# A change to a kernel

A Trainium2 kernel in raw Bass. Each change is traced through the code before it is run; then its result is given, and at the end why.

## The inputs

From the reference program:

~~~python
D_MODEL = 1024
BATCH = 1
SEQ = 1024
DEPTH = 2
DEC_BATCH = 8
DEC_SEQ = 8
PAST_LEN = 1024
PAGE_SIZE = 128
N_HEADS = 16
QK_NOPE = 64
QK_ROPE = 32
V_HEAD = 64
Q_LORA = 512
KV_LORA = 256
ROPE_THETA = 10000.0
ATTN_SCALE = (QK_NOPE + QK_ROPE) ** -0.5
Q_BLOCK = 128
POOL_WINDOWS = (2, 4, 8, 16)
N_GROUPS = 4
GROUP_W = D_MODEL // N_GROUPS
POOL_BUF = 16 - 1
D_FF = 2816
CONV_W = 3
CONV_BUF = CONV_W - 1
N_MIXERS = 2
N_MLA_LAYERS = (DEPTH + 1) // 2
N_POOL_LAYERS = DEPTH // 2
EPS = 1e-6
kernel_name = 'hybrid_mla_pool_convffn_step'
~~~

## The kernel

This version passes the check below. Parts that the changes do not touch are left out, as marked.

~~~python
import numpy as np
import concourse.bass as bass
from concourse import mybir
from contextlib import ExitStack
F32 = mybir.dt.float32
F32R = mybir.dt.float32r
I32 = mybir.dt.int32
ALU = mybir.AluOpType
ACT = mybir.ActivationFunctionType
AX = mybir.AxisListType
P = 128
D_MODEL, SEQ, DEC_B, DEC_S = 1024, 1024, 8, 8
D_FF, CONV_W = 2816, 3
KT = D_MODEL // P
NS = DEC_B * DEC_S
NT = SEQ + NS
# ... lines 17 to 22 left out
SHIFT_MIX, SCALE_MIX, GATE_MIX, SHIFT_FFN, SCALE_FFN, GATE_FFN = range(0, SIX, KT)
# ... lines 24 to 27 left out
LATE_A_PAIR = 5
LATE_GROUP = 3
GROUPS_A_PAIR = 2
COND_AT = (LATE_GROUP - 1) * N_SEQ
class Norm:
    def __init__(self, k, name, src, sq, banks, root):
        self.src, self.sq, self.banks, self.root = src, sq, banks, root
        self.tiles = src.shape[1]
        self.slots = len(sq)
        s = lambda what: k.sem(f"{name}_{what}")
        self.squared, self.added, self.summed = s("squared"), s("added"), s("summed")
        self.logged, self.rooted = s("logged"), s("rooted")
        self.adds = self.tiles.bit_length() - 1
    def bank(self, c):
        return self.banks[min(c, len(self.banks) - 1)][:, 0:CHUNKS[c][1]]
    def act_squares(self, act, c, tiles=None):
# ... lines 44 to 66 left out
    def act_root(self, k, act, c):
        root = self.rooted_row(c)
        act.wait_ge(self.summed, c + 1)
        act.activation(root, self.bank(c), ACT.Ln, scale=1.0 / (self.tiles * P), bias=k.eps[:]).then_inc(self.logged, 1)
        act.wait_ge(self.logged, c + 1)
        act.activation(root, root, ACT.Exp, scale=-0.5).then_inc(self.rooted, 1)
class Kernel:
    def __init__(self, nc, ctx, io):
        self.nc, self.ctx, self.io, self.sems = nc, ctx, io, []
        self.x = self.sbuf(ctx, "x", [P, KT, NT])
        self.ada = self.sbuf(ctx, "ada", [P, 2, SIX, N_SEQ])
        self.eps = self.sbuf(ctx, "eps", [P, 1])
        self.psum = ctx.enter_context(nc.psum_tensor("psum", [P, 8, 512], F32))
        self.banks = [self.psum[:, i, :] for i in range(8)]
# ... lines 81 to 87 left out
    def sbuf(self, ctx, name, shape, dt=F32):
        return ctx.enter_context(self.nc.sbuf_tensor(name, shape, dt))
    def sem(self, name):
        self.sems.append(self.nc.alloc_semaphore(name=name))
        return self.sems[-1]
# ... lines 93 to 96 left out
def fold_gain(k, dve, layer, which):
    first, one = ((SCALE_MIX, 1.0), (GATE_MIX, 0.0), (SCALE_FFN, 1.0), (GATE_FFN, 0.0))[which]
    part = k.ada[:, layer, first:first + KT, :]
# ... lines 100 to 105 left out
HEADS, NOPE, ROPE, V_DIM = 16, 64, 32, 64
Q_LORA, KV_LORA = 512, 256
QT, LT = Q_LORA // P, KV_LORA // P
HP = HEADS // 2
QB = SEQ // P
PAGE, PAGES = 128, 8
PAST = PAGE * PAGES
N_POOL = 80
SCALE = float((NOPE + ROPE) ** -0.5)
NEG = -1e30
PAIR_W = 2 * QT * P + 2 * LT * P
# ... lines 117 to 122 stand in the diff
def entry_cols(c):
    n = CHUNKS[c][1]
    return (ENTRY_W - n, ENTRY_W) if c == LAST_CHUNK else (0, n)
def front_stage(k, m):
    nc, io = k.nc, k.io
    ROPE_UNIT = QT + LT
    ADA_SLOTS = 3
    with ExitStack() as own:
# ... lines 131 to 134 left out
        raw = [k.sbuf(own, f"proj_raw{s}", [P, UNITS * P]) for s in range(2)]
        w_hi = k.sbuf(own, "proj_w_hi", [P, KT, UNITS * P], F32R)
        w_lo = k.sbuf(own, "proj_w_lo", [P, KT, UNITS * P], F32R)
# ... lines 138 to 145 left out
        scaled_s = wuk_room[:, 0:KT * NS].rearrange("p (k t) -> p k t", k=KT)
# ... lines 147 to 159 left out
        shift, scale = k.ada[:, 0, SHIFT_MIX:SHIFT_MIX + KT, :], k.ada[:, 0, SCALE_MIX:SCALE_MIX + KT, :]
# ... lines 161 to 163 left out
        raw_in = [k.sem(f"proj_raw_in{s}") for s in range(2)]
# ... lines 165 to 181 left out
        def _(sp):
# ... lines 183 to 189 left out
            def load_raw(kt):
                if kt >= 2:
                    sp.wait_ge(w_lo_ready, kt - 1)
                sp.dma_start(raw[kt % 2][:], io["proj_w"][kt]).then_inc(raw_in[kt % 2], 16)
# ... lines 194 to 220 left out
        def _(act):
# ... lines 222 to 227 left out
            def copy_rows(u):
# ... lines 229 to 231 left out
                act.activation(rows[:, u % 2, :], ada_out, ACT.Copy).then_inc(rows_done, 1)
            def split(kt):
                act.wait_ge(raw_in[kt % 2], 16 * (kt // 2 + 1))
                act.activation(w_hi[:, kt, :], raw[kt % 2][:], ACT.Copy).then_inc(w_hi_ready, 1)
            def hi(c, kt):
# ... lines 237 to 245 left out
            def hi_samples():
                act.wait_ge(s_scaled, 3)
                act.activation(h_hi[:, :, MAXC:ENTRY_W], scaled_s, ACT.Copy).then_inc(s_hi, 1)
            def evacuate(j, c):
                t0, w = CHUNKS[c]
                dst = cq[:, j] if j < QT else m.ckv[:, j - QT]
# ... lines 252 to 256 left out
                act.activation(dst[:, t0:t0 + w], banks[j][:, 0:w], ACT.Copy).then_inc(evac_a, 1)
# ... lines 258 to 280 left out
            def cq_hi_chunk(c):
# ... lines 282 to 286 left out
                act.activation(m.cq_hi[:, :, t0:t0 + w], cq[:, :, t0:t0 + w], ACT.Copy).then_inc(cq_hi, 1)
# ... lines 288 to 350 left out
        def _(dve):
# ... lines 352 to 368 left out
            def split(kt):
                dve.wait_ge(w_hi_ready, kt + 1)
                dve.tensor_tensor(w_lo[:, kt, :], raw[kt % 2][:], w_hi[:, kt, :], ALU.subtract).then_inc(w_lo_ready, 1)
# ... lines 372 to 391 left out
            by_seq = lambda ap: ap[:, :, 1:].unsqueeze(3).to_broadcast([P, KT, DEC_B, DEC_S])
# ... lines 393 to 406 left out
            def q_chunk(c):
                t0, w = CHUNKS[c]
                dve.wait_ge(q_norm.rooted, c + 1)
                for t in range(QT):
                    part = cq[:, t, t0:t0 + w]
# ... lines 412 to 418 left out
            def kv_chunk(c):
                t0, w = CHUNKS[c]
                dve.wait_ge(kv_norm.rooted, c + 1)
                for t in range(LT):
                    part = m.ckv[:, t, t0:t0 + w]
                    dve.scalar_tensor_tensor(part, part, gain[:, t:t + 1], kv_norm.rooted_row(c), ALU.mult, ALU.mult)\
                       .then_inc(kv_scaled, 1)
            def turn_keys(c):
                t0, w = CHUNKS[c]
                bank = banks[ROPE_UNIT]
                cols = slice(t0, t0 + w)
# ... lines 430 to 587 left out
def mla_prompt_stage(k, m):
    nc, io = k.nc, k.io
    STEPS = 2 * QB
    with ExitStack() as own:
        raw = [m.first_pair, k.sbuf(own, "pair_raw1", [P, ODD_W])[:]]
# ... lines 593 to 611 left out
        raw_in = [k.sem(f"pair_raw_in{s}") for s in range(2)]
# ... lines 613 to 621 left out
        o_done = k.sem("o_done")
# ... lines 623 to 635 left out
        ROPE_JOBS = NC
# ... lines 637 to 690 left out
        def late_group(jj, b, n):
# ... lines 692 to 695 left out
            size = min(LATE_GROUP, LATE_A_PAIR - group * LATE_GROUP)
# ... lines 697 to 720 left out
        def _(act):
# ... lines 722 to 765 left out
            def copy_late(group):
                if group:
                    g, u, size = group
# ... lines 769 to 771 left out
            def pair(i, s, jj, b, first=False, last=False):
                hi, exp = (each_step(i, first, last, *x) for x in ((-1, first_half), (1, exps)))
# ... lines 774 to 783 left out
            act.activation(wq_hi[:], raw[0][:, KV_W:PAIR_W], ACT.Copy).then_inc(wq_hi_ready, 1)
# ... lines 785 to 794 left out
        def _(dve):
# ... lines 796 to 800 left out
            def split(i, s):
                dve.wait_ge(wq_hi_ready, i + 1)
                w = split_w(i)
                dve.tensor_tensor(wq_lo[:, 0:w], raw[s][:, KV_W:KV_W + w], wq_hi[:, 0:w], ALU.subtract).then_inc(wq_lo_ready, 1)
            def cross_rope(i, c):
                t0, w = CHUNKS[c]
                number = ROPE_JOBS * (i // 2) + c
                dve.wait_ge(job_a, jobs_before(i) + jobs(i).index(("r", c)) + 1)
                wait(dve, roped, number)
                for dst, src in ((slice(0, 64), slice(64, P)), (slice(64, P), slice(0, 64))):
                    dve.tensor_tensor(by_sin[dst, 0:w], rope[src, t0:t0 + w], rot[src, 1, t0:t0 + w], ALU.mult)                       .then_inc(crossed, 1)
            def place_rope_rows(i, part, s):
# ... lines 813 to 817 left out
                if i % 2 == 0:
                    for odd in range(2):
                        src = 64 * half + 32 * odd
                        dve.tensor_copy(m.qs[to:to + 32, 2 * (i + odd) + hh, :], rope[src:src + 32, SEQ:NT])                           .then_inc(rope_sampled, 1)
# ... lines 822 to 843 left out
            def second_half(N, i, n):
# ... lines 845 to 848 left out
                wait(dve, o_done, PAIRED * i + n // 2)
                dve.tensor_copy(prob_t[s][:, 512:w], turn_bank[:, 512:w]).then_inc(turned_d, 1)
            def attended(_, i, n):
# ... lines 852 to 854 left out
                dve.wait_ge(o_done, PAIRED * i + 4 * half + 4)
# ... lines 856 to 858 left out
            def take_late(group):
                if group:
                    g, u, size = group
                    tiles = bass.ds(2 * u + 2 * KT, 2 * size)
# ... lines 863 to 868 left out
            def pair(i, s, jj, b, first=False, last=False):
                most, norm, take, lo = (each_step(i, first, last, *x) for x in
# ... lines 871 to 896 left out
        def _(pool):
            for i in range(0, HP, 2):
                for c in range(NC):
                    t0, w = CHUNKS[c]
                    part = rope[:, t0:t0 + w]
                    number = ROPE_JOBS * (i // 2) + c
                    pool.wait_ge(crossed, 2 * number + 2)
                    pool.tensor_tensor(part, part, rot[:, 0, t0:t0 + w], ALU.mult).then_inc(by_cos, 1)
                    pool.wait_ge(by_cos, number + 1)
                    pool.tensor_tensor(part, part, by_sin[:, 0:w], ALU.add).then_inc(roped, 1)
        @block.tensor
        def _(pe):
# ... lines 909 to 966 left out
            def values(N, i, n, s):
# ... lines 968 to 978 left out
                last.then_inc(o_done, 1)
            def late_products(unit, group):
                if unit:
                    u, slot, turn = unit
                    g, row, size = group
# ... lines 984 to 993 left out
            def turn_late(group):
                if group:
                    g, _, size = group
# ... lines 997 to 1026 left out
def mla_sample_stage(k, m):
    nc, io = k.nc, k.io
    KEYS = PAST + NS
# ... lines 1030 to 1036 stand in the diff
        q_rot = k.sbuf(own, "q_rot", [P, DEC_B, P])
        cache = m.cache + [k.sbuf(own, f"cache{s}", [P, PAGES, CACHE_W]) for s in range(2, SLOTS)]
        new_rows = k.sbuf(own, "new_rows", [NS, KV_LORA])
        prob = [k.sbuf(own, f"sprob{s}", [P, KEYS]) for s in range(2)]
        prob_t = [k.sbuf(own, f"sprob_t{s}", [P, (PAGES + 1) * P]) for s in range(2)]
        stats = k.sbuf(own, "sstats", [P, 2, 3])
        o_lat_t = k.sbuf(own, "o_lat_t", [P, LT, HEADS, NS])
# ... lines 1044 to 1051 left out
        exp_done, sum_inv, normed = k.sem("sexp_done"), k.sem("ssum_inv"), k.sem("snormed")
        turned, turned_a, turned_d = k.sem("sturned"), k.sem("sturned_a"), k.sem("sturned_d")
# ... lines 1054 to 1059 stand in the diff
            sp.dma_start(smask[:], io["smask"]).then_inc(smask_in, 16)
            for b in range(2, DEC_B):
# ... lines 1062 to 1067 stand in the diff
        @block.scalar
        def _(act):
            act.wait_ge(ql_done, 1)
            for hh in range(2):
                for t in range(LT):
                    dst = q_lat[:, t].rearrange("p s (a h t) -> p s a h t", h=2, t=DEC_S)[:, :, :, hh, :]
                    src = k.banks[2 * hh + t].rearrange("p (a s t) -> p s a t", s=DEC_B, t=DEC_S)
                    act.activation(dst, src, ACT.Copy).then_inc(ql_out, 1)
            act.wait_ge(new_done, 1)
            act.activation(new_rows[:], new_bank[0:NS, 0:KV_LORA], ACT.Copy).then_inc(new_out, 1)
# ... lines 1078 to 1084 left out
            for b in range(DEC_B):
                act.wait_ge(turned, b + 1)
                wait(act, o_done, b - 1)
# ... lines 1088 to 1093 stand in the diff
                act.activation(o_lat_t[:, :, :, b * DEC_S:(b + 1) * DEC_S],
                               o_bank[:, 0:LT * P].rearrange("p (l h t) -> p l h t", h=HEADS, t=DEC_S), ACT.Copy)\
                   .then_inc(o_out, 1)
        @block.vector
        def _(dve):
            dve.memset(q_rot[:], 0.0).then_inc(zeroed, 1)
            dve.wait_ge(zeroed, 1)
            for hh, r in ((0, slice(64, P)), (1, slice(0, 64))):
                src = m.qs[r].rearrange("p (a h) (s t) -> p s a h t", h=2, t=DEC_S)[:, :, :, hh, :]
                dst = q_rot[r].rearrange("p s (a h t) -> p s a h t", h=2, t=DEC_S)[:, :, :, hh, :]
# ... lines 1104 to 1127 left out
            normalise(0)
            for b in range(DEC_B):
# ... lines 1130 to 1135 stand in the diff
            dve.wait_ge(final, 1)
            dve.tensor_copy(m.o[:, :, SEQ:NT], o_bank.rearrange("p (a n) -> p a n", n=NS)).then_inc(final_out, 1)
        @block.tensor
        def _(pe):
            for t in range(LT):
                for a in range(HP):
                    for hh in range(2):
                        r = slice(64 * hh, 64 * hh + 64)
# ... lines 1144 to 1151 left out
            def score(b):
                s = b % SLOTS
                if b >= 2:
                    pe.wait_ge(cache_in[s], 16 * PAGES * (b // SLOTS + (s >= 2)))
# ... lines 1156 to 1166 left out
                pe.matmul(new, q[LT], m.kr[:, SEQ:NT], start=False, stop=True).then_inc(s_done, 1)
            pe.wait_ge(rot_set, 1)
            score(0)
            for b in range(DEC_B):
# ... lines 1171 to 1188 left out
                last.then_inc(o_done, 1)
            pe.wait_ge(o_out, DEC_B)
# ... lines 1191 to 1197 left out
class Latents:
    def __init__(self, k, ctx):
        self.o = k.x
        self.first_pair = k.x[:, KT - 2:KT, :].rearrange("p k n -> p (k n)")[:, 0:PAIR_W]
        self.ckv = k.sbuf(ctx, "ckv", [P, LT, NT])
        self.kr = k.sbuf(ctx, "kr", [P, NT])
# ... lines 1204 to 1211 stand in the diff
    def load_cache(self, sp, io, b, dst, sem):
        size = P * CACHE_W
        pool_rows = io["cache"].rearrange("g p n -> (g p n)")
        at = [sp.snap(sp.value_load(self.table[0:1, b * PAGES + j:b * PAGES + j + 1], min_val=0, max_val=N_POOL - 1)
                      * size) for j in range(PAGES)]
        for j in range(PAGES):
            sp.dma_start(dst[:, j, :], pool_rows[bass.ds(at[j], size)].rearrange("(p n) -> p n", p=P)).then_inc(sem, 16)
def mla(k):
    with ExitStack() as own:
        m = Latents(k, own)
        with ExitStack() as latent:
            base = k.nc.sbuf_base
# ... lines 1224 to 1235 left out
WINDOWS = (2, 4, 8, 16)
BUF = max(WINDOWS) - 1
GT = KT // len(WINDOWS)
SW = BUF + DEC_S
T = NT // 4
HALF = 2 * T
SAMPLE_AT = HALF - NS
# ... lines 1243 to 1248 left out
OUT_UNITS = 2 * KT
G, U, D = range(3)
# ... lines 1251 to 1254 left out
def width(half, lc):
    return T - NS if half and lc else T
# ... lines 1257 to 1262 left out
class Plan:
    def __init__(self, norms, entries=(), windows=None, products=()):
        self.norms, self.entries = norms, entries
        self.windows, self.products = windows, products
# ... lines 1267 to 1285 left out
PAST_PUT, KEPT_PUT = 40, 70
SAMPLE_WINDOWS = [(0, 55, 56), (1, 57, 58), (2, 59, 61), (3, 62, 64)]
# ... lines 1288 to 1303 stand in the diff
        self.g_lo = sb("g_lo", [P, 3, HALF], F32R)
        self.taps = sb("taps", [P, 2, 2 * PAIRS, 4])
        self.state = sb("state", [P, 2 * PAIRS, 18])
        self.carry = sb("carry", [P, 2 * PAIRS, 2])
        self.sq = sb("sq", [P, 2, T])
        self.stat = sb("stat", [P, 2, 2, T])
        self.scaled = sb("scaled", [P, 2, T])
# ... lines 1311 to 1316 stand in the diff
        self.x_in = [sem(f"x_in{i}") for i in range(2)]
        self.const_in, self.state_in, self.state_out = sem("const_in"), sem("state_in"), sem("state_out")
        self.ones_set, self.zeroed = sem("ones_set"), sem("zeroed")
        self.hi_ready = sem("hi_ready")
        self.lo_ready = sem("lo_ready")
        self.o_hi_ready, self.o_lo_ready = sem("o_hi_ready"), sem("o_lo_ready")
# ... lines 1323 to 1342 left out
        self.pool_bank = k.banks[6:8]
# ... lines 1344 to 1350 stand in the diff
def by_seq(ap):
    return ap.rearrange("p k (s t) -> p k s t", t=DEC_S)
def for_seqs(ap):
# ... lines 1354 to 1360 stand in the diff
        self.sums_d, self.sums_p = sums[0:2], sums[2:4]
        at = 4 * n
        self.w = room[:, at:at + KT * GT * P].rearrange("p (k n) -> p k n", k=KT)
        at += KT * GT * P
        if half:
            n = KT * DEC_B * SW
            self.hs = room[:, at:at + n].rearrange("p (k s n) -> p k s n", k=KT, s=DEC_B)
            at += n
            packed = room[:, 2 * GT * self.span:2 * GT * self.span + KT * N_SEQ * BUF]
            self.past = packed[:, 0:KT * DEC_B * BUF].rearrange("p (k s n) -> p k s n", k=KT, s=DEC_B)
            self.kept = packed.rearrange("p (k s n) -> p k s n", k=KT, s=N_SEQ)
            self.tail = room[:, at:at + KT * BUF].rearrange("p (k n) -> p k n", k=KT)
            at += KT * BUF
            n = GT * DEC_B * SW
            self.sums_s = [room[:, at + i * n:at + (i + 1) * n].rearrange("p (k s n) -> p k s n", k=GT, s=DEC_B)
                           for i in range(2)]
# ... lines 1377 to 1380 left out
class Chain:
    def __init__(self, k, t, half, host, layer, gates, entries, plan, by_pool, earlier=None):
        self.k, self.t, self.half, self.host, self.plan, self.earlier = k, t, half, host, plan, earlier
        part = lambda l, first: k.ada[:, l, first:first + KT, :]
        self.gates = [part(l, first) for l, first in gates]
        self.scales = [part(l, first) for l, first, _ in entries]
        self.shifts = [part(l, first) for l, _, first in entries]
        self.by_pool = by_pool
        self.by_dve = [kt for kt in range(KT) if kt not in by_pool]
        base = lambda name: earlier.after[name] if earlier else 0
        names = ("ring", "norm", "exit", "exit_s", "entry", "entry_s", "low", "low_s", "by_dve", "by_pool",
                 "window_d", "window_p", "window_f", "product", "pool")
        self.at = {name: base(name) for name in names}
        exits = len(gates)
        ffn = sum(kind == "ffn" for kind, _, _ in plan.entries)
        own = {"ring": 2 * (KT - 1) * len(plan.norms), "norm": 2 * len(plan.norms), "exit": exits,
               "exit_s": exits * half, "entry": len(entries), "entry_s": len(entries) * half,
               "low": 2 * KT * ffn, "low_s": ffn * half, "by_dve": 2 * exits * len(self.by_dve),
               "by_pool": 2 * exits * len(by_pool)}
        if plan.windows:
            self.room = PoolRoom(t, half)
            of = lambda by: sum(window_ops(half, g) for g in range(len(WINDOWS)) if (g in POOL_BY_POOL) == by)
            own |= {"window_d": of(False), "window_p": of(True) + half * sum(doublings(g) for g in range(4)),
                    "window_f": len(POOL_BY_POOL) + half * len(WINDOWS),
                    "product": 2 * len(WINDOWS), "pool": 1}
        self.after = {name: self.at[name] + own.get(name, 0) for name in names}
        self.ring = {}
        for tick in range(TICKS):
            for n, lc, i, _ in self.squares(tick):
                if i:
                    self.ring[n, lc, i] = self.at["ring"] + len(self.ring)
# ... lines 1412 to 1418 left out
        for n, (_, _, _, at, _, _) in enumerate(self.plan.norms):
# ... lines 1420 to 1439 left out
        for n, (_, _, _, _, ticks, at) in enumerate(self.plan.norms):
# ... lines 1441 to 1453 left out
        for f, (kind, _, at) in enumerate(self.plan.entries):
# ... lines 1455 to 1457 left out
        for v, at in enumerate(self.plan.products):
# ... lines 1459 to 1479 left out
        if kt in self.by_pool:
# ... lines 1481 to 1498 left out
    def act(self, act, tick):
        k, t = self.k, self.t
        for n, lc in self.sums(tick - 1):
# ... lines 1502 to 1505 left out
        for n, lc in self.sums(tick - 1):
# ... lines 1507 to 1509 left out
        for n, lc, i, kt in self.squares(tick):
# ... lines 1511 to 1526 left out
        for f, kind, lc, kt in self.entered(tick - 1):
            i = 2 * KT * (self.at["entry"] + f) + KT * lc + kt
            w = width(self.half, lc)
            scaled, shift = t.scaled[:, i % 2, 0:w], self.shifts[f][:, kt, 0:1]
            act.wait_ge(t.shifted, i + 1)
            if kind == "pool":
# ... lines 1533 to 1538 left out
                dst = t.y_tile(self.half, lc, kt)
            else:
                if self.host <= 0:
                    act.wait_ge(t.out_done, OUT_UNITS * (self.half + 1))
                elif self.half:
                    act.wait_ge(t.pool_out, 16)
                dst = t.h_tile(self.half, 0, lc, kt)
            act.activation(dst, scaled, ACT.Identity, bias=shift).then_inc(t.put, 1)
        for f, kind in self.closed(tick, 3):
            act.wait_ge(t.shifted_s, 3 * (self.at["entry_s"] + f + 1))
            if kind == "pool":
# ... lines 1550 to 1556 stand in the diff
            act.activation(self.room.hs[:, :, :, 0:BUF], self.room.past, ACT.Copy).then_inc(t.past_put, 1)
        if self.plan.windows and self.half and tick == KEPT_PUT:
            act.wait_ge(t.window_f, self.after["window_f"])
            act.wait_ge(t.put_s, self.at["entry_s"] + 1)
            act.activation(self.room.kept[:, :, 1:, :], self.room.hs[:, :, :, DEC_S:], ACT.Copy)
            act.activation(self.room.kept[:, :, 0, :], self.room.tail, ACT.Copy).then_inc(t.kept_put, 1)
        for v, g, lc in self.products(tick - 1):
# ... lines 1564 to 1569 left out
    def dve(self, dve, tick):
# ... lines 1571 to 1574 left out
        for f, kind, lc, kt in self.entered(tick):
# ... lines 1576 to 1587 left out
        for f, lc, kt in lows:
            self.dve_low(dve, f, lc, kt)
        for f, kind in self.closed(tick, 0):
            rstd = t.stat[:, 1, 1, samples].unsqueeze(1).to_broadcast([P, KT, NS])
            dve.wait_ge(t.inverted, self.norm_of_entry(f, 1) + 1)
            dve.tensor_tensor(t.scaled_s, xs, rstd, ALU.mult).then_inc(t.shifted_s, 1)
        for f, kind in self.closed(tick, 1):
            dve.wait_ge(t.shifted_s, 3 * (self.at["entry_s"] + f) + 1)
            dve.tensor_tensor(by_seq(t.scaled_s), by_seq(t.scaled_s), for_seqs(self.scales[f]), ALU.mult)\
               .then_inc(t.shifted_s, 1)
        for f, kind in self.closed(tick, 2):
            dve.wait_ge(t.shifted_s, 3 * (self.at["entry_s"] + f) + 2)
            dve.tensor_tensor(by_seq(t.scaled_s), by_seq(t.scaled_s), for_seqs(self.shifts[f]), ALU.add)\
               .then_inc(t.shifted_s, 1)
# ... lines 1602 to 1608 stand in the diff
            done = 3 * (self.at["exit_s"] + e)
            ys = t.y[:, 1, :, BUF + SAMPLE_AT:BUF + HALF]
            gate_first = self.host == 4
            if step < 2:
# ... lines 1613 to 1620 left out
                else:
                    dve.tensor_tensor(by_seq(ys), by_seq(ys), for_seqs(gate), ALU.mult).then_inc(t.gated_s, 1)
# ... lines 1623 to 1627 left out
        for n, e, lc, kt in self.applied(tick):
# ... lines 1629 to 1649 left out
    def dve_low(self, dve, f, lc, kt):
# ... lines 1651 to 1653 left out
        dve.scalar_tensor_tensor(t.h_tile(self.half, 1, lc, kt), t.scaled[:, i % 2, 0:width(self.half, lc)],
                                 self.shifts[f][:, kt, 0:1], t.h_tile(self.half, 0, lc, kt),
                                 ALU.add, ALU.subtract).then_inc(t.low, 1)
# ... lines 1657 to 1665 left out
    def dve_finals(self, dve, tick):
        t, W = self.t, self.room.span
        lo = BUF if self.half else 2 * BUF
        for g, _, at in WINDOWS_BY_POOL[self.half]:
            if at == tick:
# ... lines 1671 to 1673 left out
                dve.scalar_tensor_tensor(h, total, 1.0 / WINDOWS[g], h, ALU.mult, ALU.subtract).then_inc(t.window_f, 1)
        for g, _, at in SAMPLE_WINDOWS[:len(WINDOWS) * self.half]:
            if at == tick:
                tiles = slice(g * GT, (g + 1) * GT)
# ... lines 1678 to 1689 left out
    def add_window(self, eng, g, step, sums):
        src = sums[(step - 1) % 2] if step else self.t.y[:, self.half, g * GT:(g + 1) * GT, 0:self.room.span]
        span, lo, W = 1 << step, (1 << step) - 1, self.room.span
        return eng.tensor_tensor(sums[step % 2][:, :, lo + span:W], src[:, :, lo + span:W], src[:, :, lo:W - span],
                                 ALU.add)
    def dve_window(self, dve, g, step):
# ... lines 1696 to 1707 left out
        lo = BUF
        if not self.half:
            lo = 2 * BUF
# ... lines 1711 to 1719 left out
        dve.scalar_tensor_tensor(h[:, :, lo:W], total[:, :, lo:W], 1.0 / WINDOWS[g], h[:, :, lo:W],
                                 ALU.mult, ALU.subtract).then_inc(t.window_d, 1)
    def pool(self, pool, tick):
        k, t = self.k, self.t
        for n, lc, i, kt in self.squares(tick):
# ... lines 1725 to 1732 left out
        for n, e, lc, kt in self.applied(tick):
# ... lines 1734 to 1745 left out
    def pool_window(self, pool, g, step):
# ... lines 1747 to 1751 left out
        lo = 2 * BUF
# ... lines 1753 to 1762 left out
        elif step == n:
            pool.tensor_tensor(total[:, :, BUF:lo], total[:, :, BUF:lo],
                               t.head[:, g].unsqueeze(1).to_broadcast([P, GT, BUF]), ALU.mult).then_inc(t.window_p, 1)
# ... lines 1766 to 1768 left out
    def pool_sample_window(self, pool, g, step):
# ... lines 1770 to 1777 left out
        span, lo = 1 << step, (1 << step) - 1
# ... lines 1779 to 1782 left out
        for n, lc in self.sums(tick):
# ... lines 1784 to 1788 left out
        for v, g, lc in self.products(tick):
# ... lines 1790 to 1806 left out
def tail_stage(k):
    nc, io = k.nc, k.io
    with ExitStack() as own:
# ... lines 1810 to 1814 left out
        for half, host, plan, gates, entries, by_pool in (
                (0, -1, AFTER_OUT_A, [(0, mix)], [ffn_in(0)], every[0::2]),
                (1, 0, AFTER_OUT_B, [(0, mix)], [ffn_in(0)], every),
                (0, 1, BETWEEN, [(0, ffn), (1, mix)], [(1, SCALE_MIX, SHIFT_MIX), ffn_in(1)], every),
                (1, 2, BETWEEN, [(0, ffn), (1, mix)], [(1, SCALE_MIX, SHIFT_MIX), ffn_in(1)], every),
                (0, 3, LAST_A, [(1, ffn)], [], every),
# ... lines 1821 to 1826 left out
        number = {what: o for o, what in enumerate(order)}
# ... lines 1828 to 1852 left out
        block = own.enter_context(nc.Block())
# ... lines 1854 to 1861 stand in the diff
            def keep_state(layer):
                for s in (G, U):
# ... lines 1864 to 1870 stand in the diff
                chain.room_free(sp)
                sp.dma_start(chain.room.w, io["pool_w"]).then_inc(t.pool_w_in, 16)
                if chain.half:
                    sp.dma_start(chain.room.past, io["pool_state"]).then_inc(t.past_in, 16)
            def give_pool(chain):
                sp.wait_ge(t.kept_put, 1)
                sp.dma_start(io["pool_out"], chain.room.kept).then_inc(t.pool_out, 16)
            def give_x(chain, lc, first=0, end=KT):
                t0 = chain.half * HALF + lc * T
# ... lines 1880 to 1888 stand in the diff
                if o == 3:
# ... lines 1890 to 1923 left out
        def _(pool):
            pool.memset(t.y[:, 0, :, 0:BUF], 0.0).then_inc(t.zeroed, 1)
# ... lines 1926 to 1932 left out
            for tick in range(SLOTS):
# ... lines 1934 to 1940 stand in the diff
            elif s == D:
                if n == 0:
                    act.wait_ge(t.out_done, 2 * OUT_UNITS)
                elif n == N_PAIRS - 2:
                    act.wait_ge(t.up_done[G], 2 * N_PAIRS)
                else:
                    act.wait_ge(t.down_done, KT * min(n, N_PAIRS - 2))
            elif n == 0:
                act.wait_ge(t.out_done, 2 * (OUT_UNITS - 1 + s))
            else:
                act.wait_ge(t.up_done[s], 2 * n)
            act.activation(t.w_hi[slot(s, n)][:], t.raw[o % 2][:], ACT.Copy).then_inc(t.hi_ready, 1)
# ... lines 1953 to 1985 left out
        def put_g(act, n, lc):
            cols = slice(lc * T, lc * T + T)
            act.wait_ge(t.product, 2 * n + lc + 1)
            if n >= 3:
                act.wait_ge(t.down_done, KT * (n - 3 if n % 2 == 0 else n - 2) + 4 * (lc + 1))
# ... lines 1991 to 2006 stand in the diff
                half, kt = divmod(j, KT)
                for lc in range(2):
                    chains[0].act(act, 2 * j + lc)
                    act.wait_ge(t.out_done, 2 * j + lc + 1)
                    act.activation(t.y[:, half, kt, BUF + lc * T:BUF + lc * T + T],
                                   t.up_bank[j % 2][lc][:, 0:T], ACT.Copy).then_inc(t.out_evac, 1)
                if j + 3 < OUT_UNITS:
# ... lines 2014 to 2016 left out
            for n in range(N_PAIRS):
# ... lines 2018 to 2041 left out
                if n:
                    split_hi(act, D, n - 1)
            split_hi(act, D, N_PAIRS - 1)
            evacuate(act, U, N_PAIRS - 1, 1)
            put_g(act, N_PAIRS - 1, 1)
            for tick in range(SLOTS):
# ... lines 2048 to 2054 stand in the diff
            q, p = divmod(n, PAIRS)
            layer, half = divmod(q, 2)
            m = 2 * p + s
            first, last = (0, SAMPLE_AT if half else HALF) if s == G else (lc * T, lc * T + width(half, lc))
            u, conv = t.u[s], t.conv[s]
            done = conv_steps(s, n) + (2 * lc if s == U else 0)
            rows = u[:, 2 + SAMPLE_AT:2 + SAMPLE_AT + DEC_B * (DEC_S + 2)].rearrange("p (s t) -> p s t", t=DEC_S + 2)
# ... lines 2062 to 2075 left out
        def multiply(dve, n, lc):
            cols = slice(lc * T, lc * T + T)
# ... lines 2078 to 2081 left out
        def split_g(dve, n, lc):
            cols = slice(lc * T, lc * T + T)
# ... lines 2084 to 2095 left out
            else:
                dve.tensor_tensor(y, down_bank(r)[:, 0:T], y, ALU.add).then_inc(t.acc_done, 1)
# ... lines 2098 to 2114 stand in the diff
                chains[0].dve(dve, 2 * j)
                chains[0].dve(dve, 2 * j + 1)
                if j + 3 < OUT_UNITS:
                    split_lo(dve, "out", j + 3)
                elif j + 2 == OUT_UNITS:
                    split_lo(dve, G, 0)
# ... lines 2121 to 2170 left out
        def _(pe):
            def out_unit(j, lc):
# ... lines 2173 to 2185 stand in the diff
                    last = pe.matmul(bank, t.w_lo[slot("out", j)][:, o], hi, start=False, stop=kt == KT - 1)
                last.then_inc(t.out_done, 1)
            def down(r):
                m, lc, kt = down_tile(r)
                first = m - m % 2
# ... lines 2191 to 2197 stand in the diff
                elif r >= LAST_DOWN + 2:
                    pe.wait_ge(t.evac[G], 2 * N_PAIRS)
                elif r >= 2:
                    pe.wait_ge(t.acc_done, r - 1)
                for e in range(2):
                    o = slice((kt % 4 * 2 + e) * P, (kt % 4 * 2 + e + 1) * P)
                    hi, lo = t.g_hi[:, (first + e) % 3, cols], t.g_lo[:, (first + e) % 3, cols]
                    pe.matmul(bank, t.w_hi[i][:, o], hi, start=e == 0, stop=False)
                    pe.matmul(bank, t.w_hi[i][:, o], lo, start=False, stop=False)
                    last = pe.matmul(bank, t.w_lo[i][:, o], hi, start=False, stop=e == 1)
                last.then_inc(t.down_done, 1)
            def up(s, n, lc):
                q, p = divmod(n, PAIRS)
# ... lines 2211 to 2217 stand in the diff
                    pe.wait_ge(t.out_evac, 2 * (OUT_UNITS - 2 + s) + lc + 1)
                for kt in range(KT):
# ... lines 2220 to 2222 left out
                    if p == 0 and s == G:
                        pe.wait_ge(t.low, chains[q].after["low"] - 2 * KT + KT * lc + kt + 1)
# ... lines 2225 to 2231 stand in the diff
                    if kt == KT - 1:
                        last.then_inc(t.up_done[s], 1)
# ... lines 2234 to 2236 left out
            for j in range(OUT_UNITS):
# ... lines 2238 to 2249 left out
            for tick in range(2, SLOTS):
                chains[5].pe(pe, tick)
# ... lines 2252 to 2257 stand in the diff
        tail_stage(k)
        k.stage_done()
def columns(prompt, sample):
    rows = np.concatenate([prompt, sample.reshape(NS, -1)], axis=0)
    return np.ascontiguousarray(rows.T.reshape(-1, P, NT).transpose(1, 0, 2))
def units(w):
    kt = w.shape[0] // P
    return w.reshape(kt, P, w.shape[1] // P, P).transpose(2, 1, 0, 3).reshape(-1, P, kt * P)
def rotation():
    half = ROPE // 2
# ... lines 2268 to 2302 left out
    own = np.eye(DEC_B, dtype=bool)[None, :, :, None] & (t[:, None, None, None] >= t)
# ... lines 2304 to 2367 left out
def kernel(**inputs):
# ... lines 2369 to 2373 left out
    io = {n[3:]: nc.dram_tensor(n, list(v.shape), mybir.dt.from_np(v.dtype), kind="ExternalInput").ap()
          for n, v in arrays.items()}
    for n, shape in OUTPUTS.items():
        io[n] = nc.dram_tensor(f"out_{n}", shape, F32, kind="ExternalOutput").ap()
# ... lines 2378 to 2393 left out
~~~

## The check

Each version is built for the chip and then run in the instruction-level simulator with its race detector on. The run must end, and the outputs must be finite and agree with the reference within bounds. A version can fail by a data race, a semaphore race, a deadlock, NaN or inf, wrong values, a read of memory that it has not written, or a refusal by the build. The simulator fills memory that was never written with NaN and refuses most reads of bytes that still belong to an earlier tile. The race detector takes semaphore waits and drains, with what follows from them, as order. Queue order serves between TensorE's matmuls and transposes, except in the row-tile case below; on another engine it does not order a compute instruction's write after an earlier compute instruction's read, whatever the distance. It also counts as data races, when nothing orders them, two engines on one PSUM bank and 32-partition quadrant, reads included; two matmuls from different row tiles of one tiling mode into one bank and quadrant; and two Pool instructions in which different Q7 cores both read or both write the same 16 partitions, the cores being counted from each operand's start partition. A wait on an engine's compute instruction covers its earlier compute instructions. Most reads of SBUF or PSUM bytes last written under another tensor's name are refused, padding included.

## Change 1, to the kernel above

~~~diff
--- before.py
+++ after.py
@@ -117,6 +117,7 @@
 ODD_W = PAIR_W - QT * P
 KV_W = 2 * LT * P
 CACHE_W = KV_LORA + LT * PAGE + PAGE
+SBUF_END = 224 * 1024 - 32
 UNITS = QT + LT + 1
 LAST_CHUNK = NC - 1
 ENTRY_W = MAXC + NS
@@ -1030,7 +1031,7 @@
     SLOTS = 4
     with ExitStack() as own:
         wuk = m.wuk
-        ahead = k.sbuf(own, "ahead", [P, 2 * PAGES * CACHE_W + LT * HEADS * V_DIM])
+        ahead = k.sbuf(own, "ahead", [P, m.shift // 4 + 2 * PAGES * CACHE_W + LT * HEADS * V_DIM])
         wuv = m.wuv
         smask = k.sbuf(own, "smask", [P, DEC_B, NS])
         q_lat = k.sbuf(own, "q_lat", [P, LT, DEC_B, P])
@@ -1054,6 +1055,8 @@
         o_done, o_out = k.sem("so_done"), k.sem("so_out")
         final, final_out = k.sem("s_final"), k.sem("s_final_out")
         folded = k.sem("late_folded")
+        wo_in, wo_hi, o_hi = k.sem("wo_in"), k.sem("wo_hi"), k.sem("o_hi")
+        assert k.nc.sbuf_base <= k.ahead.top
         block = own.enter_context(nc.Block())
         @block.sync
         def _(sp):
@@ -1062,6 +1065,15 @@
                 if b >= SLOTS:
                     sp.wait_ge(o_done, b - SLOTS + 1)
                 m.load_cache(sp, io, b, cache[b % SLOTS], cache_in[b % SLOTS])
+            for j in range(2):
+                sp.dma_start(k.ahead.raw[j][:], io["wo"][j]).then_inc(wo_in, 16)
+            sp.wait_ge(wo_in, 32)
+        O_SPLIT_AT = DEC_B - 2
+        LO_FIRST = 5
+        def split_o_lo(dve, tiles):
+            for kt in tiles:
+                dve.wait_ge(o_hi, kt + 1)
+                dve.tensor_tensor(k.ahead.h[0][:, 1, kt, :], m.o[:, kt, 0:HALF], k.ahead.h[0][:, 0, kt, :], ALU.subtract)
         def wait(eng, sem, value):
             if value > 0:
                 eng.wait_ge(sem, value)
@@ -1088,6 +1100,13 @@
                 act.activation(prob_t[b % 2][:, 0:512], turn_bank[:, 0:512], ACT.Copy)
                 act.activation(prob_t[b % 2][0:NS, PAST:PAST + P], turn_bank[0:NS, PAST:PAST + P], ACT.Copy)\
                    .then_inc(turned_a, 1)
+                if b == O_SPLIT_AT:
+                    act.wait_ge(o_done, b)
+                    for kt in range(KT):
+                        act.activation(k.ahead.h[0][:, 0, kt, :], m.o[:, kt, 0:HALF], ACT.Copy).then_inc(o_hi, 1)
+                if b == DEC_B - 1:
+                    act.wait_ge(wo_in, 32)
+                    act.activation(k.ahead.w_hi[:], k.ahead.raw[0][:], ACT.Copy).then_inc(wo_hi, 1)
                 if b + 1 < DEC_B:
                     exps(b + 1)
                 act.wait_ge(o_done, b + 1)
@@ -1130,6 +1149,14 @@
                 dve.wait_ge(turned, b + 1)
                 wait(dve, o_done, b - 1)
                 dve.tensor_copy(prob_t[b % 2][:, 512:PAST], turn_bank[:, 512:PAST]).then_inc(turned_d, 1)
+                if b == O_SPLIT_AT:
+                    dve.wait_ge(o_done, b)
+                    split_o_lo(dve, range(LO_FIRST))
+                if b == DEC_B - 1:
+                    split_o_lo(dve, range(LO_FIRST, KT))
+                    dve.wait_ge(o_done, b)
+                    dve.wait_ge(wo_hi, 1)
+                    dve.tensor_tensor(k.ahead.w_lo[:], k.ahead.raw[0][:], k.ahead.w_hi[:], ALU.subtract)
                 if b + 1 < DEC_B:
                     maxes(b + 1)
                     normalise(b + 1)
@@ -1204,8 +1231,9 @@
         self.qs = k.sbuf(ctx, "qs", [P, HEADS, NS])
         self.wuk = k.sbuf(ctx, "wuk", [P, HP, KV_LORA])
         self.table = k.sbuf(ctx, "page_table", [1, DEC_B * PAGES], I32)
-        self.base = k.nc.sbuf_base
         size = 4 * PAGES * CACHE_W
+        self.base = max(k.nc.sbuf_base, k.ahead.h_end - 2 * size)
+        self.shift = self.base - k.nc.sbuf_base
         self.cache = [k.nc.alloc_sbuf_tensor_at(f"cache{s}", [P, PAGES, CACHE_W], F32, offset=self.base + s * size)
                       for s in range(2)]
         self.wuv = k.nc.alloc_sbuf_tensor_at("wuv", [P, LT, HEADS * V_DIM], F32, offset=self.base + 2 * size)
@@ -1288,16 +1316,29 @@
 LAST_A = Plan([("y", IN_ORDER, Y_SQUARES, (15, 15), paced(17), None)])
 LAST_B = Plan([("y", IN_ORDER, [[0] * KT, [1] * (KT // 2) + [3] * (KT // 2)], (1, 3), [[3] * KT, [5] * KT], (4, 5, 5))])
 LAST_SUM_AT = 11
+class Ahead:
+    def __init__(self, k):
+        self.base = 32 * -(-k.nc.sbuf_base // 32)
+        tensor = lambda name, shape, dt, at: k.nc.alloc_sbuf_tensor_at("t_" + name, shape, dt, offset=at)
+        part, tile = 4 * 2 * KT * HALF, 4 * D_MODEL
+        half_at = (self.base + part, self.base)
+        self.h = [tensor(f"h{i}", [P, 2, KT, HALF], F32R, half_at[i]) for i in range(2)]
+        self.rooms = [tensor(f"room{i}", [P, 2 * KT * HALF], F32, half_at[i]) for i in range(2)]
+        self.h_end = self.base + 2 * part
+        self.w_lo = tensor("out_w_lo", [P, D_MODEL], F32R, self.h_end)
+        self.low_end = self.h_end + tile
+        self.top = SBUF_END - 3 * tile
+        self.raw = [tensor(f"raw{i}", [P, D_MODEL], F32, self.top + i * tile) for i in range(2)]
+        self.w_hi = tensor("out_w_hi", [P, D_MODEL], F32R, self.top + 2 * tile)
 class Tail:
     def __init__(self, k, own):
         sb = lambda name, shape, dt=F32: k.sbuf(own, "t_" + name, shape, dt)
-        self.h = sb("h", [P, 2, 2, KT, HALF], F32R)
-        self.rooms = k.nc.alloc_sbuf_tensor_at("t_rooms", [P, 2, 2 * KT * HALF], F32,
-                                               offset=k.nc.sbuf_base - 4 * KT * HALF * 4)
+        ahead = k.ahead
+        sb("ahead", [P, (ahead.low_end - ahead.base) // 4])
+        self.h, self.rooms, self.raw = ahead.h, ahead.rooms, ahead.raw
+        self.w_hi = [sb("w_hi0", [P, D_MODEL], F32R), ahead.w_hi, sb("w_hi2", [P, D_MODEL], F32R)]
+        self.w_lo = [sb("w_lo0", [P, D_MODEL], F32R), ahead.w_lo, sb("w_lo2", [P, D_MODEL], F32R)]
         self.y = sb("y", [P, 2, KT, BUF + HALF])
-        self.raw = [sb(f"raw{i}", [P, D_MODEL]) for i in range(2)]
-        self.w_hi = [sb(f"w_hi{i}", [P, D_MODEL], F32R) for i in range(3)]
-        self.w_lo = [sb(f"w_lo{i}", [P, D_MODEL], F32R) for i in range(3)]
         self.u = [sb(f"u{s}", [P, 2 + HALF + 2 * DEC_B]) for s in range(2)]
         self.conv = [sb(f"conv{s}", [P, HALF]) for s in range(2)]
         self.g_hi = sb("g_hi", [P, 3, HALF], F32R)
@@ -1311,6 +1352,7 @@
         self.ones = sb("ones", [P, 1])
         self.ls = sb("ls", [P, KT])
         self.head = sb("head", [P, len(WINDOWS), BUF])
+        assert k.nc.sbuf_base <= ahead.top
         self.scaled_s = self.sq[:].rearrange("p a n -> p (a n)")[:, 0:KT * NS].rearrange("p (k t) -> p k t", k=KT)
         sem = lambda name: k.sem("t_" + name)
         self.raw_in = [sem(f"raw_in{i}") for i in range(2)]
@@ -1344,7 +1386,7 @@
     def y_tile(self, half, lc, kt):
         return self.y[:, half, kt, BUF + lc * T:BUF + lc * T + width(half, lc)]
     def h_tile(self, half, part, lc, kt):
-        return self.h[:, half, part, kt, lc * T:lc * T + width(half, lc)]
+        return self.h[half][:, part, kt, lc * T:lc * T + width(half, lc)]
 def x_tile(k, half, lc, kt):
     t0 = half * HALF + lc * T
     return k.x[:, kt, t0:t0 + width(half, lc)]
@@ -1354,7 +1396,7 @@
     return ap[:, :, 1:].unsqueeze(3).to_broadcast([P, KT, DEC_B, DEC_S])
 class PoolRoom:
     def __init__(self, t, half):
-        room = t.rooms[:, half]
+        room = t.rooms[half]
         self.span = BUF + (SAMPLE_AT if half else HALF)
         n = GT * self.span
         sums = [room[:, i * n:(i + 1) * n].rearrange("p (k n) -> p k n", k=GT) for i in range(4)]
@@ -1550,7 +1592,7 @@
                 act.wait_ge(t.past_put, 1)
                 dst = self.room.hs[:, :, :, BUF:]
             else:
-                dst = by_seq(t.h[:, 1, 0, :, SAMPLE_AT:HALF])
+                dst = by_seq(t.h[1][:, 0, :, SAMPLE_AT:HALF])
             act.activation(dst, by_seq(t.scaled_s), ACT.Copy).then_inc(t.put_s, 1)
         if self.plan.windows and self.half and tick == PAST_PUT:
             act.wait_ge(t.past_in, 16)
@@ -1602,7 +1644,7 @@
         for f, kind in self.closed(tick, 4):
             if kind == "ffn":
                 dve.wait_ge(t.put_s, self.at["entry_s"] + f + 1)
-                dve.tensor_tensor(t.h[:, 1, 1, :, SAMPLE_AT:HALF], t.scaled_s, t.h[:, 1, 0, :, SAMPLE_AT:HALF],
+                dve.tensor_tensor(t.h[1][:, 1, :, SAMPLE_AT:HALF], t.scaled_s, t.h[1][:, 0, :, SAMPLE_AT:HALF],
                                   ALU.subtract).then_inc(t.low_s, 1)
         for n, e, step in self.gated_samples(tick):
             gate = self.gates[e]
@@ -1854,8 +1896,8 @@
         @block.sync
         def _(sp):
             def load(o):
-                if o >= 2:
-                    sp.wait_ge(t.lo_ready, o - 1)
+                if o > 2:
+                    sp.wait_ge(t.lo_ready, o - 2)
                 sp.dma_start(t.raw[o % 2][:], unit(*order[o])).then_inc(t.raw_in[o % 2], 16)
             def conv_state(layer):
                 sp.dma_start(t.state[:], io["conv_state"][:, layer]).then_inc(t.state_in, 16)
@@ -1864,7 +1906,8 @@
                     sp.wait_ge(t.evac[s], 4 * PAIRS * (layer + 1))
                 sp.dma_start(io["conv_out"][:, layer], t.state[:]).then_inc(t.state_out, 16)
             def take_x(half):
-                sp.wait_ge(t.o_lo_ready, KT * (half + 1))
+                if half:
+                    sp.wait_ge(t.o_lo_ready, KT)
                 cols = slice(half * HALF, (half + 1) * HALF)
                 sp.dma_start(k.x[:, :, cols], io["x"][:, :, cols]).then_inc(t.x_in[half], 16)
             def take_pool(chain):
@@ -1880,9 +1923,9 @@
                 chain.x_ready(sp, 0, lc, end - 1)
                 chain.x_ready(sp, 0, lc, end - 2)
                 sp.dma_start(io["x_out"][:, first:end, t0:t0 + T], k.x[:, first:end, t0:t0 + T]).then_inc(t.x_out, 16)
-            for o in range(OUT_UNITS + 1):
+            for o in range(2, OUT_UNITS + 1):
                 load(o)
-                if o == 1:
+                if o == 2:
                     sp.dma_start(t.taps[:], io["taps"]).then_inc(t.const_in, 16)
                     sp.dma_start(t.ls[:], io["pool_scale"]).then_inc(t.const_in, 16)
                     sp.dma_start(t.head[:], io["pool_head"]).then_inc(t.const_in, 16)
@@ -1934,7 +1977,8 @@
                 chains[5].pool(pool, tick)
         def split_hi(act, s, n):
             o = number[s, n]
-            act.wait_ge(t.raw_in[o % 2], 16 * (o // 2 + 1))
+            if o >= 2:
+                act.wait_ge(t.raw_in[o % 2], 16 * (o // 2))
             if s == "out":
                 if n >= 3:
                     act.wait_ge(t.out_done, 2 * (n - 2))
@@ -1991,16 +2035,10 @@
             act.activation(t.g_hi[:, n % 3, cols], t.conv[G][:, cols], ACT.Copy).then_inc(t.g_hi_ready, 1)
         @block.scalar
         def _(act):
-            def split_o(half):
-                for kt in range(KT):
-                    cols = slice(half * HALF, (half + 1) * HALF)
-                    act.activation(t.h[:, half, 0, kt, :], k.x[:, kt, cols], ACT.Copy).then_inc(t.o_hi_ready, 1)
-                    if half == 0 and kt == 0:
-                        split_hi(act, "out", 0)
-            split_o(0)
             split_hi(act, "out", 1)
             split_hi(act, "out", 2)
-            split_o(1)
+            for kt in range(KT):
+                act.activation(t.h[1][:, 0, kt, :], k.x[:, kt, HALF:NT], ACT.Copy).then_inc(t.o_hi_ready, 1)
             act.wait_ge(t.const_in, 48)
             act.wait_ge(t.zeroed, 1)
             for j in range(OUT_UNITS):
@@ -2048,7 +2086,7 @@
                 chains[5].act(act, tick)
         def split_lo(dve, s, n):
             o = number[s, n]
-            dve.wait_ge(t.hi_ready, o + 1)
+            dve.wait_ge(t.hi_ready, o)
             i = slot(s, n)
             dve.tensor_tensor(t.w_lo[i][:], t.raw[o % 2][:], t.w_hi[i][:], ALU.subtract).then_inc(t.lo_ready, 1)
         def convolve(dve, s, n, lc):
@@ -2098,17 +2136,12 @@
         @block.vector
         def _(dve):
             dve.memset(t.ones[:], 1.0).then_inc(t.ones_set, 1)
-            for half in range(2):
-                for kt in range(KT):
-                    cols = slice(half * HALF, (half + 1) * HALF)
-                    dve.wait_ge(t.o_hi_ready, KT * half + kt + 1)
-                    dve.tensor_tensor(t.h[:, half, 1, kt, :], k.x[:, kt, cols], t.h[:, half, 0, kt, :], ALU.subtract)\
-                       .then_inc(t.o_lo_ready, 1)
-                    if half == 0 and kt == 0:
-                        split_lo(dve, "out", 0)
-                if half == 0:
-                    split_lo(dve, "out", 1)
-                    split_lo(dve, "out", 2)
+            split_lo(dve, "out", 1)
+            split_lo(dve, "out", 2)
+            for kt in range(KT):
+                dve.wait_ge(t.o_hi_ready, kt + 1)
+                dve.tensor_tensor(t.h[1][:, 1, kt, :], k.x[:, kt, HALF:NT], t.h[1][:, 0, kt, :], ALU.subtract)\
+                   .then_inc(t.o_lo_ready, 1)
             dve.wait_ge(t.const_in, 48)
             dve.wait_ge(t.zeroed, 1)
             for j in range(OUT_UNITS):
@@ -2173,13 +2206,14 @@
                 half = j // KT
                 cols = slice(lc * T, lc * T + T)
                 bank = t.up_bank[j % 2][lc][:, 0:T]
-                pe.wait_ge(t.lo_ready, number["out", j] + 1)
+                if j:
+                    pe.wait_ge(t.lo_ready, number["out", j])
                 if j >= 2:
                     pe.wait_ge(t.out_evac, 2 * (j - 2) + lc + 1)
                 for kt in range(KT):
-                    if j % KT == 0 and lc == 0:
-                        pe.wait_ge(t.o_lo_ready, KT * half + kt + 1)
-                    hi, lo = t.h[:, half, 0, kt, cols], t.h[:, half, 1, kt, cols]
+                    if j == KT and lc == 0:
+                        pe.wait_ge(t.o_lo_ready, kt + 1)
+                    hi, lo = t.h[half][:, 0, kt, cols], t.h[half][:, 1, kt, cols]
                     o = slice(kt * P, kt * P + P)
                     pe.matmul(bank, t.w_hi[slot("out", j)][:, o], hi, start=kt == 0, stop=False)
                     pe.matmul(bank, t.w_hi[slot("out", j)][:, o], lo, start=False, stop=False)
@@ -2191,7 +2225,7 @@
                 i = slot(D, m)
                 bank = down_bank(r)[:, 0:T]
                 cols = slice(lc * T, lc * T + T)
-                pe.wait_ge(t.lo_ready, number[D, m] + 1)
+                pe.wait_ge(t.lo_ready, number[D, m])
                 pe.wait_ge(t.g_lo_ready, 2 * (first + 1) + lc + 1)
                 if r >= LAST_DOWN + 4:
                     pe.wait_ge(t.acc_done, r - 3)
@@ -2211,7 +2245,7 @@
                 half = q % 2
                 cols = slice(lc * T, lc * T + T)
                 bank = t.up_bank[s][lc][:, 0:T]
-                pe.wait_ge(t.lo_ready, number[s, n] + 1)
+                pe.wait_ge(t.lo_ready, number[s, n])
                 if n:
                     pe.wait_ge(t.evac[s], 2 * (n - 1) + lc + 1)
                 else:
@@ -2225,7 +2259,7 @@
                         if half and lc and kt == 0:
                             pe.wait_ge(t.low_s, chains[q].after["low_s"])
                     o = slice(kt * P, kt * P + P)
-                    hi, lo = t.h[:, half, 0, kt, cols], t.h[:, half, 1, kt, cols]
+                    hi, lo = t.h[half][:, 0, kt, cols], t.h[half][:, 1, kt, cols]
                     pe.matmul(bank, t.w_hi[s][:, o], hi, start=kt == 0, stop=False)
                     pe.matmul(bank, t.w_hi[s][:, o], lo, start=False, stop=False)
                     last = pe.matmul(bank, t.w_lo[s][:, o], hi, start=False, stop=kt == KT - 1)
@@ -2252,6 +2286,7 @@
 def program(nc, io):
     with ExitStack() as ctx:
         k = Kernel(nc, ctx, io)
+        k.ahead = Ahead(k)
         with ExitStack() as front:
             k.front(front)
             mla(k)
~~~

### Trace

1. Hunks in order.
 - `SBUF_END` = 229344 is added.
 - The sample-stage `ahead` reservation grows by `m.shift // 4`.
 - Semaphores `wo_in`, `wo_hi`, `o_hi` and a space assert appear.
 - SP loads `wo` units 0 and 1 into `k.ahead.raw`.
 - ACT and DVE split `m.o[:, :, 0:HALF]` into `k.ahead.h[0]`, and unit 0 into `k.ahead.w_hi` and `k.ahead.w_lo`.
 - `Latents.base` becomes a max with `k.ahead.h_end - 2 * size`, moving `cache0`, `cache1` and `wuv`.
 - `Ahead` fixes addresses, and `Tail` takes its tensors from it.
 - `h` and `rooms` are indexed per half.
 - `load`, `take_x`, `split_hi`, `split_lo`, `out_unit`, `down` and `up` get new counts.
 - `split_o(0)` and the unit 0 splits leave the tail; `program` creates `Ahead`.

2. Raw slots and counts. Is any count one off? SP now starts with `range(2, OUT_UNITS + 1)`. For o=2, raw[0] is loaded with no wait; its former content was unit 0, split in the previous stage. For o=3, raw[1] waits for `lo_ready` 1, which is unit 1, the first split in the tail. For o=16 it waits for 14, which is unit 14. `split_hi` waits 16 for o=2 and for o=3, since each is the first load on its semaphore; o=16 waits for 128, the eighth even load. These agree.

3. `hi_ready` after unit o is o, and `split_lo` waits for o. `lo_ready` after order entry o is o, and the three PE places wait for `number[...]`. Unit 0 has no wait, but lies in the earlier stage. SP's closing `wait_ge(wo_in, 32)` covers the two DMAs. Earlier splits are separated by the end of that stage's `Block`; the body of `stage_done` is left out.

4. Does unit 0 use the `Ahead` weight slot? `slot` is left out, but G with n=0 waits for out_done 30 (units 0 to 14), U for 32 (through unit 15). These waits fit a slot of (j+1)%3, so unit 14 uses slot 0, unit 15 slot 1, unit 0 slot 1. Slot 1 is `ahead.w_hi` and `ahead.w_lo`. Handles match on both sides, so the names agree.

5. `take_x(0)` lost its wait. Half 0 of `k.x` is now read only by the sample-stage split, complete before the tail. Half 1 waits for `o_lo_ready` 8; the last DVE subtract has waited for `o_hi_ready` 8, so both readers are finished. PE unit 8 (`j == KT`) waits for kt+1, from 1 to 8.

6. Can the added waits deadlock? At b=6, ACT and DVE wait for `o_done` 6, given by the values of b=5. ACT issues eight `o_hi` increments; DVE takes five at b=6 and three at b=7. At b=7, ACT waits for `wo_in` 32. SP reaches those loads after b=7's cache load, which waits for `o_done` 4. DVE then waits for `wo_hi`, which ACT raises before its wait for `o_done` 8. No cycle appears.

7. Tail space. After `low_end`: four weights 16384, y 35776, u 4496, conv 4352, g_hi and g_lo 13056, taps, state and carry about 4.9 KB, sq, stat and scaled 8704, the rest under 300 bytes. That is about 88 KB. With x 34816 and ada 3456 below, plus 73728 for `ahead`, the total is near 200 KB against `top` = 217056. This is clear.

8. Sample space. `smask` 2048, `q_lat` 8192, `q_rot` 4096, two caches 40960, `new_rows` 1024, `prob` 8704, `prob_t` 9216, `stats` 24, `o_lat_t` 8192 make 82456. Above the reserved area this ends near 199 KB. `raw` and `w_hi` at `top` therefore touch nothing live.

9. Where does `h[0]` lie? Let A be `Ahead.base`. `part` = 4·2·8·544 = 34816, so `h[0]` is A+34816 to A+69632 and `h_end` = A+69632. `Latents` takes `ckv` 8704, `kr` 4352, `qs` 4096, `wuk` 8192, table 256, in all 25600, above whatever `k.front` allocates, F (left out). `size` is 20480, so `h_end - 2 * size` = A+28672. For F below 3072 the max picks that value; `cache0` is A+28672 to A+49152, `cache1` ends at A+69632. So `h[0]` lies inside caches 0 and 1. Their last users are b=4 and b=5, and `wait_ge(o_done, 6)` covers both. This access closes for that F.

10. What lies under `w_lo`? `self.w_lo` starts at `h_end` and is 4096 bytes: A+69632 to A+73728. `self.wuv` is at `self.base + 2 * size`. With the max on its second operand this is exactly `h_end`, and `wuv` takes 8192 bytes. The first half of `wuv`, its whole t=0 plane, has the same addresses as `w_lo`.

11. Is `wuv` dead by then? At b=7 DVE does `wait_ge(o_done, b)`, then `wo_hi`, then writes `k.ahead.w_lo[:]`. `o_done` 7 says only that b=0 to 6 are attended. PE later does `pe.wait_ge(o_out, DEC_B)`, then makes the result copied by `dve.tensor_copy(m.o[:, :, SEQ:NT], o_bank...)`. The matmuls at 1191 to 1197 are left out, but turning `o_lat_t` into head outputs needs `wuv`, held by this stage as `wuv = m.wuv`. `o_out` 8 comes after that wait for 7, so `wuv` is still needed.

12. Does anything order the two? The `w_lo` write has no `then_inc`, and DVE's next shown step is `wait_ge(final, 1)`. PE's last wait is on ACT's `o_out`, and ACT waits for nothing from DVE after `turned_d`. The DVE write and the PE read are unordered. If the write lands first, the read also meets bytes of another name.

13. Could F remove the overlap? It needs F of at least 7168, which puts `wuv` at A+73728 or later; beyond 9216, table and `wuk` would start to fall under `h[0]`. The max and the `m.shift` term have a purpose only when F is small. F is not printed, so this remains the uncertainty.

14. Weighing. Counts, slots and space close. The finding is `w_lo` over the first half of `wuv`, unordered with the final product. It is first met as a data race between DVE and PE on SBUF, with refusal of the renamed bytes as the rival form. A pass would rest on a `k.front` allocation between about 7 and 9 KiB.

Verdict before the run: it fails with a data race (chance of passing: 27 in 100).

### Result

The version failed with a data race.

~~~text
RaceCondition: Single-core race (core 0)
READ(wuv_59) without proper synchronization with prior op WRITE(t_out_w_lo_53) which is DVE instruction #903, but this READ is only synchronized with DVE instructions through #899.
Prior Instruction I-8666 : DVE TensorTensor wait:S[wo_hi]>=1 out=[dt.float32r@t_out_w_lo_53_set:[[1024, 128], [1, 1024]]] in=[dt.float32@t_raw0_54_set:[[1024, 128], [1, 1024]], dt.float32r@t_out_w_hi_56_set:[[1024, 128], [1, 1024]]] op=AluOpType.subtract 
Current Instruction I-9055 :  PE Matmult wait:S[so_out]>=8 out=[dt.float32@psum_set+3072:[[4096, 64], [1, 64]]] in=[dt.float32@o_lat_t_set:[[2048, 128], [1, 64]], dt.float32@wuv_59_set:[[2048, 128], [1, 64]]] start_tensor_calc=True stop_tensor_calc=False tile_size=(128, 64) tile_position=(0, 0) 
  F
~~~

## Trying a fix

Steps 10 to 12 found it: the write by DVE #903 of `t_out_w_lo_53` meets the PE read of `wuv_59`, which is synchronised with DVE only through #899. The line at fault places `w_lo` at `h_end`; this repair takes bytes free of `wuv`. The message is cut at "F".

~~~diff
--- before.py
+++ after.py
@@ -1326,9 +1326,9 @@
         self.rooms = [tensor(f"room{i}", [P, 2 * KT * HALF], F32, half_at[i]) for i in range(2)]
         self.h_end = self.base + 2 * part
-        self.w_lo = tensor("out_w_lo", [P, D_MODEL], F32R, self.h_end)
-        self.low_end = self.h_end + tile
-        self.top = SBUF_END - 3 * tile
+        self.low_end = self.h_end
+        self.top = SBUF_END - 4 * tile
         self.raw = [tensor(f"raw{i}", [P, D_MODEL], F32, self.top + i * tile) for i in range(2)]
         self.w_hi = tensor("out_w_hi", [P, D_MODEL], F32R, self.top + 2 * tile)
+        self.w_lo = tensor("out_w_lo", [P, D_MODEL], F32R, self.top + 3 * tile)
 class Tail:
     def __init__(self, k, own):
~~~

`w_lo` now lies beside `w_hi`, above the sample stage's allocations, so `wuv` keeps its bytes until the final product. `top` falls to 212960, still above the sample stage's end near 199 KB, and both asserts guard it; the tail reserves 4096 bytes less below. Caches and `wuv` stay where they were. The remaining risk is a second fault in the tail, whose slots and counts rest partly on left-out lines. Chance of passing: 80 in 100.

The patched version was refused by the build.

~~~text
AssertionError: 
  line 2413, in kernel: program(nc, io)
  line 2292, in program: mla(k)
  line 1262, in mla: mla_sample_stage(k, m)
  line 1059, in mla_sample_stage: assert k.nc.sbuf_base <= k.ahead.top
~~~

### A second try, on top of the first

The first cause stands untested, because its patch fell short: lowering `top` by one tile, from 217056 to 212960, took space that the sample stage uses. That stage met the same assert with 217056 in the first version, so its end lies between the two; the forecast's 199 KB was too low, likely by the 16 KiB descriptor scratch that the Trainium skill's SBUF page gives. Raising `base` by 4096 instead would likely overrun as well. So `top` returns, and `w_lo` needs a lower place already dead at b=7. Cache slot 2 serves b=2 and b=6, and `o_done` 7 covers both. It starts 8192+2048+8192+4096 = 22528 bytes past the start of `wuv` and holds 20480. In the tail, four weights and `g_hi`, `g_lo` end at `h_end` + 29440, inside that slot.

~~~diff
--- before.py
+++ after.py
@@ -1326,22 +1326,25 @@
         self.rooms = [tensor(f"room{i}", [P, 2 * KT * HALF], F32, half_at[i]) for i in range(2)]
         self.h_end = self.base + 2 * part
-        self.low_end = self.h_end
-        self.top = SBUF_END - 4 * tile
+        self.low_at = self.h_end + 4 * tile + 2 * 4 * 3 * HALF
+        self.w_lo = tensor("out_w_lo", [P, D_MODEL], F32R, self.low_at)
+        self.low_end = self.low_at + tile
+        self.top = SBUF_END - 3 * tile
         self.raw = [tensor(f"raw{i}", [P, D_MODEL], F32, self.top + i * tile) for i in range(2)]
         self.w_hi = tensor("out_w_hi", [P, D_MODEL], F32R, self.top + 2 * tile)
-        self.w_lo = tensor("out_w_lo", [P, D_MODEL], F32R, self.top + 3 * tile)
 class Tail:
     def __init__(self, k, own):
         sb = lambda name, shape, dt=F32: k.sbuf(own, "t_" + name, shape, dt)
         ahead = k.ahead
-        sb("ahead", [P, (ahead.low_end - ahead.base) // 4])
+        sb("ahead", [P, (ahead.h_end - ahead.base) // 4])
         self.h, self.rooms, self.raw = ahead.h, ahead.rooms, ahead.raw
         self.w_hi = [sb("w_hi0", [P, D_MODEL], F32R), ahead.w_hi, sb("w_hi2", [P, D_MODEL], F32R)]
         self.w_lo = [sb("w_lo0", [P, D_MODEL], F32R), ahead.w_lo, sb("w_lo2", [P, D_MODEL], F32R)]
+        self.g_hi = sb("g_hi", [P, 3, HALF], F32R)
+        self.g_lo = sb("g_lo", [P, 3, HALF], F32R)
+        assert k.nc.sbuf_base <= ahead.low_at
+        sb("low_room", [P, (ahead.low_end - k.nc.sbuf_base) // 4])
         self.y = sb("y", [P, 2, KT, BUF + HALF])
         self.u = [sb(f"u{s}", [P, 2 + HALF + 2 * DEC_B]) for s in range(2)]
         self.conv = [sb(f"conv{s}", [P, HALF]) for s in range(2)]
-        self.g_hi = sb("g_hi", [P, 3, HALF], F32R)
-        self.g_lo = sb("g_lo", [P, 3, HALF], F32R)
         self.taps = sb("taps", [P, 2, 2 * PAIRS, 4])
         self.state = sb("state", [P, 2 * PAIRS, 18])
~~~

With `wuv` at `h_end` or a few KiB above, `w_lo` sits wholly within cache slot 2, whose last products precede `o_done` 7, already awaited by DVE. The sample stage keeps its size, and the tail only reorders its reservations, with an assert before the hole. The risks are padding that trips that assert, a left-out reader of slot 2, and a later tail fault that the first race hid. These seem smaller than the fit. Chance of passing: 84 in 100.

The patched version passed the check.

The run confirms that the space asserts hold and that no order is missing in the simulator; the patched version was not run on a chip. The patch cures the fault: `w_lo` leaves the bytes of `wuv`, and no wait is added. It gives up no overlap or part of the change, and the printed lines show no other place to mend. That the last reads of cache slot 2 come before `o_done` 7 rests partly on left-out lines. The scratch as reason for the low 199 KB was a guess that no run tested. The overrun with `Latents.base` raised by 4096 follows from the first try's refusal: a stage end above 212960, plus 4096, is above 217056.

## Why change 1 failed

The deciding rule, from the Trainium skill's architecture page, is that engines run in parallel and only semaphores order them. Before the change the tail's low weights were written only in the tail's own `Block`, after the sample stage and its final product had ended. On a chip the write can overwrite weights before PE reads them, so harm is real (not run).

The trace in hindsight. Steps 10 to 12 decided it and hold. Steps 9, 10 and 13 rested on the unprinted F; the message shows `wuv` and `t_out_w_lo` overlapping, so the pass case of F at 7168 or more is excluded. Step 11 inferred the reader of `wuv` from left-out lines; I-9055 confirms it. Step 4's slot formula was inferred and stays unprinted. Step 8's total near 199 KB is too low: the first try's refusal puts the sample stage's end above 212960, though its conclusion holds with `top` at 217056. Step 7's total near 200 KB starts from the same count of what lies below and may be too low as well; its conclusion holds, since the assert in `Tail` passed in the first version. The renamed-bytes refusal in step 14 is the same overlap, which the patched version lacks.

To carry over. When a next stage's tensor is written early at a fixed address, compute which live tensors of the current stage lie there and check that the wait before the write covers each one's last reader; a wait that retires the attention steps does not retire weights used by the final product.
